# A change to a kernel

A Trainium2 kernel in raw Bass. Each change is traced through the code before it is run; then its result is given, and at the end why.

## The inputs

From the reference program:

~~~python
D_MODEL = 1024
BATCH = 1
SEQ = 1024
DEPTH = 1
CHUNK = 64
N_MEM = 256
EPS = 1e-6
GDN_HEADS = 4
GDN_DK = 128
GDN_DV = 128
CONV_K = 4
DSA_HEADS = 8
DSA_HD = 64
IDX_HEADS = 16
IDX_HD = 64
TOPK_MAX = 256
XA_HEADS = 4
XA_HD = 128
D_FF = ((8 * D_MODEL + 3 * 256 - 1) // (3 * 256)) * 256
GDN_KEY_DIM = GDN_HEADS * GDN_DK
GDN_VAL_DIM = GDN_HEADS * GDN_DV
GDN_CONV_CH = 2 * GDN_KEY_DIM + GDN_VAL_DIM
DSA_DIM = DSA_HEADS * DSA_HD
IDX_Q_DIM = IDX_HEADS * IDX_HD
IN_SPLITS = (GDN_CONV_CH, GDN_VAL_DIM, GDN_HEADS, GDN_HEADS,
             DSA_DIM, DSA_DIM, DSA_DIM, IDX_Q_DIM, IDX_HD, IDX_HEADS)
D_IN = GDN_CONV_CH + GDN_VAL_DIM + 2 * GDN_HEADS + 3 * DSA_DIM + IDX_Q_DIM + IDX_HD + IDX_HEADS
D_MIX = GDN_VAL_DIM + DSA_DIM
XA_DIM = XA_HEADS * XA_HD
kernel_name = "hybrid_gdn_dsa_memxattn_block"
_drawn_inputs = setup_inputs
def setup_inputs(seed: int = 0) -> dict:
    key = jax.random.key(seed)
    ks = jax.random.split(key, 24)
    f32 = jnp.float32
    def dense(k, fan_in, fan_out):
        return jax.random.normal(k, (DEPTH, fan_in, fan_out), f32) * fan_in ** -0.5
    def gain(k, n):
        return 1.0 + 0.02 * jax.random.normal(k, (DEPTH, n), f32)
    x = jax.random.normal(ks[0], (BATCH, SEQ, D_MODEL), f32)
    mem = jax.random.normal(ks[1], (BATCH, N_MEM, D_MODEL), f32)
    dt = jnp.exp(jax.random.uniform(ks[6], (DEPTH, GDN_HEADS), f32, np.log(1e-3), np.log(1e-1)))
    return {
        "x": x,
        "mem": mem,
        "g_mix": gain(ks[2], D_MODEL),
        "w_in": dense(ks[3], D_MODEL, D_IN),
        "conv_w": jax.random.normal(ks[4], (DEPTH, CONV_K, GDN_CONV_CH), f32) * CONV_K ** -0.5,
        "a_log": jnp.log(jax.random.uniform(ks[5], (DEPTH, GDN_HEADS), f32, 1.0, 16.0)),
        "dt_bias": dt + jnp.log(-jnp.expm1(-dt)),
        "g_gdn_out": gain(ks[7], GDN_DV),
        "g_q_dsa": gain(ks[8], DSA_HD),
        "g_k_dsa": gain(ks[9], DSA_HD),
        "w_out": dense(ks[10], D_MIX, D_MODEL),
        "g_xattn": gain(ks[11], D_MODEL),
        "g_mem": gain(ks[12], D_MODEL),
        "w_xq": dense(ks[13], D_MODEL, XA_DIM),
        "w_xkv": dense(ks[14], D_MODEL, 2 * XA_DIM),
        "g_xq": gain(ks[15], XA_HD),
        "g_xk": gain(ks[16], XA_HD),
        "w_xo": dense(ks[17], XA_DIM, D_MODEL),
        "g_ffn": gain(ks[18], D_MODEL),
        "w_gu": dense(ks[19], D_MODEL, 2 * D_FF),
        "w_down": dense(ks[20], D_FF, D_MODEL),
    }
def setup_inputs(seed=0):
    import zlib
    import numpy as np
    out = dict(_drawn_inputs(seed))
    spreads = {}
    factors = {'g_gdn_out': 6.555,
     'g_q_dsa': 8.0,
     'g_k_dsa': 8.0,
     'g_xattn': 8.0,
     'g_mem': 8.0,
     'g_xq': 8.0,
     'g_xk': 8.0,
     'g_ffn': 4.264}
    for name, (base, spread) in spreads.items():
        noise = np.random.default_rng([zlib.crc32(name.encode()), seed]).standard_normal(out[name].shape)
        drawn = base * np.exp(spread * noise) if base else spread * noise
        out[name] = __import__('jax').numpy.asarray(drawn.astype(out[name].dtype))
    for name, factor in factors.items():
        out[name] = (out[name] * factor).astype(out[name].dtype)
    return out
~~~

## The kernel

This version passes the check below. Parts that the changes do not touch are left out, as marked.

~~~python
from contextlib import ExitStack
import concourse.bass as bass
from concourse import mybir
F32 = mybir.dt.float32
F32R = mybir.dt.float32r
ALU = mybir.AluOpType
ACT = mybir.ActivationFunctionType
AX = mybir.AxisListType.X
P = 128
SEQ, D, N_MEM = 1024, 1024, 256
CHUNK = 64
KT = D // P
TT = SEQ // P
BANK = 512
HALVES = SEQ // BANK
EPS = 1e-6
GH, GD = 4, 128
# ... lines 18 to 31 left out
RING = 3
class Steps:
    def __init__(self, sem, names):
        self.sem, self.names, self.n = sem, list(names), 0
        self.at = {x: i + 1 for i, x in enumerate(self.names)}
    def value(self, name, rnd=0):
        return rnd * len(self.names) + self.at[name]
    def mark(self, ins, name, rnd=0):
        self.n += 1
        assert self.n == self.value(name, rnd), (name, rnd, self.n)
        ins.then_inc(self.sem, 1)
        return ins
    def wait(self, eng, name, rnd=0):
        eng.wait_ge(self.sem, self.value(name, rnd))
def chunks(n):
    return [(c, min(BANK, n - c)) for c in range(0, n, BANK)]
def build_layer(nc, x, mem, g_mix, w_in, conv_w, a_log, dt_bias, g_gdn_out, g_q_dsa, g_k_dsa, w_out,
                g_xattn, g_mem, w_xq, w_xkv, g_xq, g_xk, w_xo, g_ffn, w_gu, w_down, out):
    ctx = ExitStack()
    with ctx:
        base = (nc.sbuf_base + 63) // 64 * 64
        def at(name, shape, kb, dt=F32):
            return nc.alloc_sbuf_tensor_at(name, shape, dt, offset=base + int(kb * KB))
        def sem(name):
            return ctx.enter_context(nc.semaphore(name))
        def steps(name, names):
            return Steps(sem(name), names)
        ps = ctx.enter_context(nc.psum_tensor("ps", [P, 8, BANK], F32))
        z_dram = nc.dram_tensor("z_spill", (GH, P, SEQ), F32, kind="Internal").ap()
        d_dram = nc.dram_tensor("dsa_spill", (12, P, SEQ), F32, kind="Internal").ap()
        cur = [0.0]
        def small(name, cols):
            t = at(name, [P, cols], cur[0])
            cur[0] += (cols * 4 + 31) // 32 * 32 / KB
            return t
        ident = small("ident", P)
        Ublk = small("Ublk", P)
        Mblk = small("Mblk", P)
        Us = small("Us", CHUNK)
        Ms = small("Ms", CHUNK)
# ... lines 72 to 78 stand in the diff
        ones1 = small("ones1", 2)
        zero1 = small("zero1", 2)
        eps_t = small("eps_t", 2)
        wba = small("wba", TT * 24)
        top8 = small("top8", 16)
        ss = small("ss", 128)
        sd = small("sd", 128)
        rs = small("rs", 128)
        beta = small("beta", 32)
        gdec = small("gdec", 32)
        nbed = small("nbed", 32)
        erem = small("erem", 32)
        lastb = small("lastb", 64)
        gtmp = small("gtmp", 32 * 4)
# ... lines 93 to 100 stand in the diff
        WR = at("WR", [P, RING, 1024], 20)
        WS = at("WS", [P, RING, 2, 1024], 32, F32R)
        HS = at("HS", [P, 2, KT, SEQ], 56, F32R)
        X = at("X", [P, TT, D], 120)
# ... lines 105 to 111 left out
        QKV = at("QKV", [P, 12, SEQ], 120)
# ... lines 113 to 119 left out
        TTm = at("TTm", [P, 2, BANK], 88)
        QKm = at("QKm", [P, 2, BANK], 92)
        nkbd = at("nkbd", [P, 8 * P], 96)
        Tm = at("Tm", [P, BANK], 100)
        Xm = at("Xm", [P, BANK], 102)
        Ym = at("Ym", [P, BANK], 104)
        Am = at("Am", [P, BANK], 106)
        gam = at("gam", [P, 2, BANK], 108)
        gMU = at("gMU", [P, 2, BANK], 112)
        S = at("S", [P, 2, BANK], 116)
# ... lines 130 to 136 stand in the diff
        vtok = at("vtok", [P, TT, BANK], 56)
        sqd = at("sqd", [P, 8, SEQ], 72)
        PT = at("PT", [P, 2, SEQ], 72)
        dtok = at("dtok", [P, BANK], 80)
# ... lines 141 to 166 left out
        N_OUT = len(units)
# ... lines 168 to 174 left out
        N_FF = len(units)
# ... lines 176 to 201 left out
        met = sem("met")
        meetings = [0, 0, 0]
        def meet(i, eng):
            meetings[i] += 1
            eng.drain().then_inc(met, 1)
            eng.wait_ge(met, 3 * meetings[i])
# ... lines 208 to 217 left out
                    sem(f"{tag}_{x}") for x in ("ss", "sd", "rs", "xn", "tr", "hi", "lo"))
        def dst_of(m, part, t, j):
            return m.dst[:, part, 4 * j:4 * j + 4, t * P:(t + 1) * P]
        def blocks(bank):
            return ps[:, bank, :].rearrange("p (k c) -> p k c", c=P)
        def norm_act(act, m):
# ... lines 224 to 227 left out
            for t in range(m.n):
# ... lines 229 to 231 left out
                act.activation(junk[:, t % 2, :], m.X[:, t, :], ACT.Square,
                               accum_out=ss[:, t:t + 1]).then_inc(m.ss, 1)
                act.wait_ge(m.ss, t + 1)
                act.activation(sd[:, t:t + 1], ss[:, t:t + 1], ACT.Sqrt, bias=eps_t[:, 0:1],
                               scale=1.0 / D).then_inc(m.sd, 1)
# ... lines 237 to 323 left out
        norm1 = Norm("n1", X, TT, HS, lambda e, t: e.wait_ge(x_in[t // 2], 16))
        norm_m = Norm("nm", M0, 2, MS, lambda e, t: e.wait_ge(m_in, 16))
        m_in = sem("mem_in")
        norm2 = Norm("n2", X, TT, HS, lambda e, t: e.wait_ge(down_add, 16 * 3 + 2 * t + 2))
        norm3 = Norm("n3", X, TT, HS, lambda e, t: e.wait_ge(down_add, 16 * 5 + 2 * t + 2))
        LV = range(1, 6)
        g0p = steps("g0_pe", ["stat", "sums"] + [f"bc{e}" for e in range(16)])
        g0a = steps("g0_act", ["beta", "abs", "exp", "ln", "ea"] + [f"sq{u}" for u in range(8)]
                    + ["sd", "ed", "erem", "last"])
# ... lines 333 to 351 stand in the diff
        heads = [(t, h) for t in range(TT) for h in range(SH)]
        ptc = [0]
        for t, h in heads:
            ptc.append(ptc[-1] + len(chunks((t + 1) * P)))
# ... lines 356 to 366 left out
        f_sil, f_prod, f_hi, f_lo = sem("ff_silu"), sem("ff_prod"), sem("ff_hi"), sem("ff_lo")
        out_sem = sem("out_stored")
        def bc(ap, shape):
# ... lines 370 to 387 stand in the diff
            def load(n, view=None, split_at=None):
                if n >= RING:
                    sp.wait_ge(w_split, n + 1 - RING)
# ... lines 391 to 395 left out
                elif N_OUT <= n < N_KV or n >= N_XO:
                    sp.dma_start(WR[:, slot, :], units[n]).then_inc(landed[slot], 16)
                else:
                    sp.dma_start(WR[:, slot, :].rearrange("p (k c) -> p k c", c=P), units[n]).then_inc(landed[slot], 16)
            xv = x[0].rearrange("(t p) d -> p t d", p=P)
            for i in range(4):
                sp.dma_start(X[:, 2 * i:2 * i + 2, :], xv[:, 2 * i:2 * i + 2, :]).then_inc(x_in[i], 16)
                if i == 0:
                    sp.dma_start(gB[:, :], g_mix[0:1, :].to_broadcast([P, D])).then_inc(gB_in, 16)
            sp.dma_start(stage[0:48, :], conv_w[0].rearrange("k (u p) -> (k u) p", p=P)).then_inc(row_in, 16)
            for r, g, n in ((48, g_gdn_out, P), (49, g_q_dsa, SD), (50, g_k_dsa, SD), (51, g_xq, P), (52, g_xk, P)):
                for c in range(0, P, n):
                    sp.dma_start(stage[r:r + 1, c:c + n], g[0:1, :]).then_inc(row_in, 16)
            sp.dma_start(dtB[:, :], dt_bias[0:1, :].to_broadcast([P, 4])).then_inc(row_in, 16)
            sp.dma_start(alB[:, :], a_log[0:1, :].to_broadcast([P, 4])).then_inc(row_in, 16)
            for n in range(N_OUT + 2 * RING):
# ... lines 412 to 424 stand in the diff
            sp.dma_start(X[:, :, :], xv).then_inc(xr_in, 16)
            sp.wait_ge(hs_lo, 8)
            sp.dma_start(M0[:, :, :], mem[0].rearrange("(t p) d -> p t d", p=P)).then_inc(m_in, 16)
            for n in range(N_OUT + 2 * RING, N_KV + 2 * RING):
                load(n)
            sp.wait_ge(norm_m.xn, 2)
            sp.dma_start(gB[:, :], g_xattn[0:1, :].to_broadcast([P, D])).then_inc(gB_in, 16)
            for n in range(N_KV + 2 * RING, N_XQ + 2 * RING):
                load(n)
            sp.wait_ge(norm2.xn, TT)
            sp.dma_start(gB[:, :], g_ffn[0:1, :].to_broadcast([P, D])).then_inc(gB_in, 16)
            for n in range(N_XQ + 2 * RING, N_FF):
                load(n)
            with sp.Fori(0, FFG) as g:
                for j in range(PER):
                    slot = (N_FF + j) % RING
                    sp.wait_ge(w_split, g * PER + (N_FF + j + 1 - RING))
# ... lines 442 to 445 left out
                    else:
                        sp.dma_start(WR[:, slot, :], w_dn0[bass.ds(g * 256 + (j - 4) * P, P), :]).then_inc(landed[slot], 16)
# ... lines 448 to 452 left out
        def _(pool):
# ... lines 454 to 477 left out
            def split_of(n):
                free = None
                if n >= RING:
                    kind, count = freed[n - RING]
                    free = (unit_done, count) if kind == "up" else (down_out, 16 * count)
                split(n, n % RING, landed_at[n], free, KT * N_SMALL if n == 0 else 1024)
# ... lines 484 to 501 left out
                    step(pool.memset(lev, 1.0))
                    select(lev, [[-2 * w, nb], [0, w]], -w, 1)
                    select(lev, [[2 * w, nb], [0, w]], 2 * w - 1, -1)
# ... lines 505 to 511 stand in the diff
                for j in range(PER):
                    slot = (N_FF + j) % RING
                    if j == 0:
# ... lines 515 to 523 left out
        gO, gQ, gK, gXQ, gXK = (cols_t[:, c:c + 1] for c in (48, 53, 50, 54, 52))
# ... lines 525 to 528 left out
        def rows_of(c):
            r0 = CHUNK * (c % 2)
            return c // 4, slice(r0, r0 + CHUNK), r0, 4 * ((c % 4) // 2)
        @block.tensor
        def _(pe):
# ... lines 534 to 547 left out
            for a in range(8):
                pe.wait_ge(qi_ev, a + 1)
                for i in range(PER_A):
                    e = a * PER_A + i
                    _, j, t, c, w = entries[e]
# ... lines 553 to 569 left out
            g0d.wait(pe, "g")
# ... lines 571 to 573 left out
            g0d.wait(pe, "rq")
            for e in range(16):
                u, half = e // 2, e % 2
                if e >= 4:
                    g0d.wait(pe, f"n{e - 4}")
# ... lines 579 to 584 left out
            def per_unit(b, fn):
                for ul in range(8):
                    for par in range(2):
# ... lines 588 to 596 stand in the diff
                    for src, b0 in ((4, 0), (8, 2)):
                        for tl in range(2):
                            tok = slice((2 * b + tl) * P, (2 * b + tl + 1) * P)
# ... lines 600 to 607 stand in the diff
                            c = slice(c0, c0 + CHUNK)
                            return pe.matmul(ps[r, bank, ul * CHUNK:(ul + 1) * CHUNK], QKV[:, 4 + ul % 4, c],
                                             QKV[:, src + ul % 4, c], start=True, stop=True)
# ... lines 611 to 620 stand in the diff
                            col = 8 * b + 4 * j + q
# ... lines 622 to 648 stand in the diff
                            c = slice(ul * CHUNK, (ul + 1) * CHUNK)
                            mm = pe.matmul(ps[:, 2 + par, c], nkbd[r, ul * P:(ul + 1) * P], TTm[r, B, c],
# ... lines 651 to 683 stand in the diff
                sp_.mark(mm, "s", c)
                for h in range(4):
                    mm = pe.matmul(ps[r, 5, h * P:(h + 1) * P], QKm[r, B, (u0 + h) * CHUNK:(u0 + h + 1) * CHUNK],
# ... lines 687 to 707 stand in the diff
                    pe.wait_ge(v_ev, t - 1)
# ... lines 709 to 714 stand in the diff
                if e >= 4:
                    d0d.wait(pe, f"n{e - 4}")
                for q in range(4):
# ... lines 718 to 880 left out
        def _(act):
# ... lines 882 to 937 left out
            for v in range(16):
# ... lines 939 to 947 left out
                act.dma_start(z_dram[v] if v < 4 else d_dram[v - 4], cacc[:, v % 2, :]).then_inc(spilled[v % 2], 16)
# ... lines 949 to 952 left out
            g0d.wait(act, "z")
            g0a.mark(act.activation(gtmp[:, 32:64], gtmp[:, 0:32], ACT.Abs), "abs")
            g0a.wait(act, "abs")
            g0a.mark(act.activation(gtmp[:, 32:64], gtmp[:, 32:64], ACT.Exp, scale=-1.0), "exp")
            g0a.wait(act, "exp")
# ... lines 958 to 961 left out
            g0p.wait(act, "stat")
            g0a.mark(act.activation(sd[:, 0:64], ps[:, 4, 0:64], ACT.Sqrt, bias=eps_t[:, 0:1]), "sd")
            g0p.wait(act, "sums")
            g0a.mark(act.activation(gtmp[:, 96:128], ps[:, 5, 0:32], ACT.Exp), "ed")
# ... lines 966 to 1021 stand in the diff
                n = (t + 1) * P
                act.wait_ge(mx, i + 1)
                if h == 0 and t >= 2:
                    act.wait_ge(drp, t - 1)
                act.activation(L[:, i % 3, 0:n], L[:, i % 3, 0:n], ACT.Exp, bias=sm8[:, i % 4:i % 4 + 1],
                               accum_out=sm8[:, 8 + 8 * (t % 2) + h:9 + 8 * (t % 2) + h]).then_inc(ex, 1)
            def pt_of(i):
# ... lines 1029 to 1031 left out
                for k, (c, w) in enumerate(chunks((t + 1) * P)):
                    act.wait_ge(ptr, ptc[i] + k + 1)
                    act.activation(PT[:, i % 2, c:c + w], ps[:, 4 + (ptc[i] + k) % 2, 0:w], ACT.Copy).then_inc(pte, 1)
            N = len(heads)
            def y_tile(t):
                act.wait_ge(dtr, t + 1)
                act.activation(yB[:, :, t * P:(t + 1) * P], blocks(6 + t % 2), ACT.Copy).then_inc(dyb, 1)
# ... lines 1039 to 1051 left out
            for a in range(8):
                n = N_KV + a
                act.wait_ge(unit_done, ups[n] + 1)
                dst = kX if a < 4 else vX
# ... lines 1056 to 1075 left out
            def xprobs(t):
# ... lines 1077 to 1079 left out
                for h in range(4):
                    act.activation(Pb[:, t % 2, h * N_MEM:(h + 1) * N_MEM],
                                   ps[:, 2 * (t % 2) + h // 2, (h % 2) * N_MEM:(h % 2 + 1) * N_MEM], ACT.Exp,
                                   bias=sm8[:, 4 * (t % 2) + h:4 * (t % 2) + h + 1],
                                   accum_out=sm8[:, 8 + 4 * (t % 2) + h:9 + 4 * (t % 2) + h]).then_inc(xex, 1)
# ... lines 1085 to 1116 left out
        def _(dve):
# ... lines 1118 to 1137 left out
            def top_rounds(count):
                for i in range(taken[0], min(taken[0] + count, len(PAIRS) * ROUNDS)):
                    ts = PAIRS[i // ROUNDS]
                    for k, t in enumerate(ts):
                        if i:
                            dve.wait_ge(topk, 4 * i - 1 + k)
                        dve.max(top8[:, 8 * k:8 * k + 8], score[:, EOFF[t]:EOFF[t + 1]]).then_inc(topk, 1)
                    for k, t in enumerate(ts):
                        dve.wait_ge(topk, 4 * i + 1 + k)
                        s = score[:, EOFF[t]:EOFF[t + 1]]
                        dve.match_replace(s, top8[:, 8 * k:8 * k + 8], s, TAKEN).then_inc(topk, 1)
                    taken[0] = i + 1
# ... lines 1150 to 1168 left out
            g0d.wait(dve, "max")
            g0a.wait(dve, "ln")
            g0d.mark(dve.tensor_tensor(gtmp[:, 64:96], gtmp[:, 64:96], gtmp[:, 32:64], ALU.add), "sp")
            g0d.wait(dve, "sp")
            g0a.wait(dve, "ea")
            g0d.mark(dve.scalar_tensor_tensor(th(gdec), th(gtmp, 64), -1.0, bc(alB[:, :].unsqueeze(1), [P, TT, 4]),
                                              ALU.mult, ALU.mult), "g")
            g0a.wait(dve, "sd")
            g0d.mark(dve.reciprocal(rs[:, 0:64], sd[:, 0:64]), "rs")
            g0d.wait(dve, "rs")
            g0d.mark(dve.tensor_scalar(rs[:, 0:32], rs[:, 0:32], GD ** -0.5, None, ALU.mult), "rq")
            g0a.wait(dve, "ed")
            g0d.mark(dve.scalar_tensor_tensor(nbed[:, :], gtmp[:, 96:128], -1.0, beta[:, :], ALU.mult, ALU.mult), "nbed")
            for e in range(16):
                u, c = e // 2, slice((e % 2) * BANK, (e % 2 + 1) * BANK)
                g0p.wait(dve, f"bc{e}")
                g0d.mark(dve.tensor_tensor(QKV[:, u, c], QKV[:, u, c], ps[:, e % 4, :], ALU.mult), f"n{e}")
            dve.wait_ge(consts, 2)
            clink(dve.scalar_tensor_tensor(negdist[:, :], negdist[:, :], -1.0, negdist[:, :], ALU.mult, ALU.min))
            clink(dve.memset(negdist[0:CHUNK, SEQ - CHUNK:SEQ], -BIG))
            meet(2, dve)
            def v4(t, c0=0):
# ... lines 1191 to 1200 stand in the diff
                        gp.wait(dve, "w1", b - 1)
                    for tl in range(2):
                        sc = slice(8 * b + 4 * tl, 8 * b + 4 * tl + 4)
                        gp.wait(dve, f"k{tl}", b)
                        for dst, by, name in ((nkbd[:, tl * BANK:(tl + 1) * BANK], nbed, "nk"),
                                              (kdec[:, B, tl * BANK:(tl + 1) * BANK], erem, "kd")):
                            gd.mark(dve.tensor_tensor(v4(dst), v4(ps[:, tl, :]), bc(by[:, sc].unsqueeze(2), [P, 4, P]),
                                                      ALU.mult), f"{name}{tl}", b)
                    for tl in range(2):
                        sc = slice(8 * b + 4 * tl, 8 * b + 4 * tl + 4)
# ... lines 1211 to 1287 stand in the diff
                u, c = e // 2, slice((e % 2) * BANK, (e % 2 + 1) * BANK)
                d0p.wait(dve, f"bc{e}")
                d0d.mark(dve.scalar_tensor_tensor(qk[:, u, c], qk[:, u, c], gQ if u < 4 else gK, ps[:, e % 4, :],
                                                  ALU.mult, ALU.mult), f"n{e}")
# ... lines 1292 to 1300 left out
            def out_tile(t):
                dve.wait_ge(pvs, SH * (t + 1))
                sums = sm8[:, 8 + 8 * (t % 2):16 + 8 * (t % 2)]
                dve.reciprocal(sm8[:, 24:32], sums).then_inc(drp, 1)
# ... lines 1305 to 1307 left out
                dve.tensor_tensor(dtok[:, :].rearrange("p (h c) -> p h c", c=SD),
                                  ps[:, 6 + t % 2, :].rearrange("p (h c) -> p h c", c=SD),
                                  bc(sm8[:, 24:32].unsqueeze(2), [P, SH, SD]), ALU.mult).then_inc(dnd, 1)
# ... lines 1311 to 1410 left out
~~~

## The check

Each version is built for the chip and then run in the instruction-level simulator with its race detector on. The run must end, and the outputs must be finite and agree with the reference within bounds. A version can fail by a data race, a semaphore race, a deadlock, NaN or inf, wrong values, a read of memory that it has not written, or a refusal by the build. The simulator fills memory that was never written with NaN and refuses most reads of bytes that still belong to an earlier tile.

## Change 1, to the kernel above

~~~diff
--- before.py
+++ after.py
@@ -72,7 +72,6 @@
         I64 = small("I64", CHUNK)
         Lev = small("Lev", 6 * CHUNK)
         negdist = small("negdist", SEQ)
-        g_at = cur[0]
         gB = small("gB", D)
         half_ones = small("half_ones", 2 * P)
         blk2 = small("blk2", 2)
@@ -93,8 +92,6 @@
         dtB = small("dtB", 4)
         alB = small("alB", 4)
         sm8 = small("sm8", 64)
-        zs = small("zs", BANK)
-        gj = small("gj", P)
         stage = small("stage", P)
         cols_t = small("cols_t", 56)
         assert cur[0] <= 20, cur[0]
@@ -130,7 +127,8 @@
         yA = at("yA", [P, 4, SEQ], 186)
         Sl = at("Sl", [P, BANK], 202)
         vn = at("vn", [P, BANK], 204)
-        otok = at("otok", [P, 2, BANK], g_at)
+        osq = at("osq", [P, 4, SEQ], 56)
+        zS = at("zS", [P, 4, SEQ], 104)
         qk = at("qk", [P, 8, SEQ], 120)
         vraw = at("vraw", [P, 4, SEQ], 152)
         yB = at("yB", [P, 4, SEQ], 152)
@@ -333,19 +331,21 @@
         g0d = steps("g0_dve", ["z", "max", "sp", "g", "rs", "rq", "nbed"] + [f"n{e}" for e in range(16)])
         gp = steps("gdn_pe", ["k0", "k1", "v0", "v1", "GQ", "diff", "db0", "db1", "x0"]
                    + [f"{x}{s}" for s in LV for x in (("y", "zt", "z") if s < 5 else ("y", "zt"))] + ["w0", "w1"])
-        gd = steps("gdn_dve", ["nk0", "kd0", "nk1", "kd1", "vb0", "vb1", "gM", "gU", "bM", "A1", "Q1", "A",
-                               "Q", "qd0", "qd1", "X0", "T0", "TT0"]
-                   + [f"{x}{s}" for s in LV for x in (("X", "TT", "T") if s < 5 else ("X", "TT"))])
+        gd = steps("gdn_dve", ["nk0", "kd0", "nk1", "kd1", "vb0", "vb1", "A1", "Q1", "qd0", "qd1", "TT0"]
+                   + [f"{x}{s}" for s in LV for x in (("TT", "T") if s < 5 else ("TT",))])
         ga = steps("gdn_act", ["gA", "gQ", "e0", "e1"] + [f"y{s}" for s in LV] + ["w0", "w1"])
-        sp_ = steps("scan_pe", ["v", "s", "o"])
-        sd_ = steps("scan_dve", ["vn", "S", "Sl"])
-        sa_ = sem("scan_act")
-        tp, td, ta = (steps("gpost_pe", ["tr"]), steps("gpost_dve", ["r", "on", "y"]),
-                      steps("gpost_act", ["q0", "q1", "q2", "q3", "sd"]))
+        gl = steps("gdn_pool", ["gM", "gU", "bM", "A", "Q", "X0", "T0"] + [f"X{s}" for s in LV])
+        sp_, sd_ = steps("scan_pe", ["v", "s", "o"]), steps("scan_dve", ["S"])
+        sa_, sl_ = steps("scan_act", ["vn", "ot"]), steps("scan_pool", ["Sl"])
+        tp = steps("gpost_pe", [f"tr{i}" for i in range(TT)])
+        td = steps("gpost_dve", [f"s{h}" for h in range(4)] + ["r"] + [f"on{h}" for h in range(4)]
+                   + [f"y{i}" for i in range(TT)])
+        ta = steps("gpost_act", [f"q{h}" for h in range(4)] + ["sd"])
         z_in = sem("z_in")
         qk_in = [sem(f"qk_in{i}") for i in range(3)]
         d0p = steps("d0_pe", ["stat"] + [f"bc{e}" for e in range(16)])
-        d0a = steps("d0_act", [f"sq{u}" for u in range(8)] + ["sd"])
+        QK_ORDER = [4, 5, 6, 7, 0, 1, 2, 3]
+        d0a = steps("d0_act", [f"sq{u}" for u in QK_ORDER] + ["sd"])
         d0d = steps("d0_dve", ["rs"] + [f"n{e}" for e in range(16)])
         v_tr, v_ev = sem("v_tr"), sem("v_ev")
         lg, Lw, mx, ex, ptr, pte, pvs = (sem("dsa_" + x) for x in ("lg", "L", "max", "exp", "ptr", "pt", "pv"))
@@ -370,18 +370,19 @@
             return ap.to_broadcast(shape)
         def unit_b(t, c0, n):
             return t[:, c0:c0 + n].unsqueeze(2)
+        PREP = ["in", "gq", "mask", "decay", "x0"] + [f"{x}{s}" for s in LV for x in "yz"] + ["w"]
+        def gdn_order(prep, scan_v, scan_s):
+            for part in PREP:
+                prep(0, part)
+            for c in range(SEQ // CHUNK):
+                parts = PREP[4 * (c % 4):4 * (c % 4) + 4] if c // 4 < 3 else []
+                scan_v(c)
+                for part in parts[:2]:
+                    prep(c // 4 + 1, part)
+                scan_s(c)
+                for part in parts[2:]:
+                    prep(c // 4 + 1, part)
         MEET_GDN, MEET_DSA = 3, 5
-        def gdn_order(prep, scan, post):
-            for s in range(9):
-                prep(0, s)
-            for c in range(SEQ // CHUNK):
-                scan(c)
-                if c // 4 < 3:
-                    for s in ((0, 1), (2, 3), (4, 5), (6, 7, 8))[c % 4]:
-                        prep(c // 4 + 1, s)
-                if c % 2 == 0 and c:
-                    post(c // 2 - 1)
-            post(TT - 1)
         block = ctx.enter_context(nc.Block())
         @block.sync
         def _(sp):
@@ -412,13 +413,11 @@
                 load(n)
             for s in spilled:
                 sp.wait_ge(s, 16 * 8)
-            for t in range(TT):
-                if t:
-                    td.wait(sp, "y", t - 1)
-                sp.dma_start(zs[:, :].rearrange("p (h c) -> p h c", c=P),
-                             z_dram[:, :, t * P:(t + 1) * P].rearrange("h p c -> p h c")).then_inc(z_in, 16)
             sp.wait_ge(met, 3 * MEET_GDN)
-            for i, dst in enumerate((qk[:, 0:4, :], qk[:, 4:8, :], vraw[:, :, :])):
+            sp.dma_start(zS[:, :, :], z_dram.rearrange("u p c -> p u c")).then_inc(z_in, 16)
+            for i, dst in ((2, vraw[:, :, :]), (1, qk[:, 4:8, :]), (0, qk[:, 0:4, :])):
+                if i == 0:
+                    tp.wait(sp, f"tr{TT - 1}")
                 sp.dma_start(dst, d_dram[4 * i:4 * i + 4].rearrange("u p c -> p u c")).then_inc(qk_in[i], 16)
             sp.dma_start(gB[:, :], g_mem[0:1, :].to_broadcast([P, D])).then_inc(gB_in, 16)
             sp.wait_ge(met, 3 * MEET_DSA)
@@ -505,7 +504,54 @@
             step(pool.iota(negdist[:, :], pattern=[[-1, SEQ]], base=SEQ - P, channel_multiplier=1,
                            allow_small_or_imprecise_dtypes=True))
             pool.drain().then_inc(consts, 1)
-            for n in range(RING, N_FF):
+            for n in range(RING, N_OUT + RING):
+                split_of(n)
+            def v8(ap):
+                return ap.rearrange("p (u c) -> p u c", c=CHUNK)
+            def mask_of(m):
+                return bc(m.unsqueeze(1), [P, 8, CHUNK])
+            def prep(b, part):
+                B = b % 2
+                if part == "in":
+                    if b:
+                        gp.wait(pool, "w1", b - 1)
+                    else:
+                        g0d.wait(pool, "g")
+                        g0a.wait(pool, "beta")
+                    for dst, by, m, name in ((gMU[:, 0, :], gdec, Ms, "gM"), (gMU[:, 1, :], gdec, Us, "gU"),
+                                             (Xm[:, :], beta, Ms, "bM")):
+                        if b == 0 and name == "gM":
+                            pool.wait_ge(met, 3 * 2)
+                        gl.mark(pool.tensor_tensor(v8(dst), bc(by[:, 8 * b:8 * b + 8].unsqueeze(2), [P, 8, CHUNK]),
+                                                   mask_of(m[:, :]), ALU.mult), name, b)
+                elif part == "mask":
+                    gd.wait(pool, "A1", b)
+                    gl.wait(pool, "bM", b)
+                    gl.mark(pool.tensor_tensor(Am[:, :], Am[:, :], Xm[:, :], ALU.mult), "A", b)
+                    gd.wait(pool, "Q1", b)
+                    gl.mark(pool.tensor_tensor(v8(QKm[:, B, :]), v8(QKm[:, B, :]), mask_of(Us[:, :]), ALU.mult), "Q", b)
+                    gl.wait(pool, "A", b)
+                    gl.mark(pool.tensor_tensor(v8(Xm[:, :]), v8(Am[:, :]), mask_of(Lev[:, 0:CHUNK]), ALU.mult), "X0", b)
+                    gl.wait(pool, "X0", b)
+                    gl.mark(pool.tensor_tensor(v8(Tm[:, :]), mask_of(I64[:, :]), v8(Xm[:, :]), ALU.subtract), "T0", b)
+                elif part[0] == "z" or part == "decay":
+                    s = 1 if part == "decay" else int(part[1]) + 1
+                    if s > 5:
+                        return
+                    if s <= 2:
+                        gd.wait(pool, "qd1", b)
+                    else:
+                        gp.wait(pool, f"y{s - 2}", b)
+                    gl.mark(pool.tensor_tensor(v8(gam[:, s % 2, :]), v8(Am[:, :]),
+                                               mask_of(Lev[:, s * CHUNK:(s + 1) * CHUNK]), ALU.mult), f"X{s}", b)
+            def scan_s(c):
+                l0 = 32 * ((c + 1) % 2) + 4 * (min(c + 1, 15) // 2)
+                sd_.wait(pool, "S", c)
+                sl_.mark(pool.tensor_tensor(Sl[:, :].rearrange("p (h c) -> p h c", c=P),
+                                            S[:, (c + 1) % 2, :].rearrange("p (h c) -> p h c", c=P),
+                                            bc(lastb[:, l0:l0 + 4].unsqueeze(2), [P, 4, P]), ALU.mult), "Sl", c)
+            gdn_order(prep, lambda c: None, scan_s)
+            for n in range(N_OUT + RING, N_FF):
                 split_of(n)
             land0 = [have[i] for i in range(RING)]
             with pool.Fori(0, FFG) as g:
@@ -588,9 +634,9 @@
                         r = slice(CHUNK * par, CHUNK * par + CHUNK)
                         mm = fn(ul, par, r)
                 return mm
-            def prep(b, stage_no):
+            def prep(b, part):
                 B = b % 2
-                if stage_no == 0:
+                if part == "in":
                     if b:
                         gd.wait(pe, "TT5", b - 1)
                         ga.wait(pe, "w1", b - 1)
@@ -600,8 +646,8 @@
                             for h in range(4):
                                 mm = pe.transpose(ps[:, b0 + tl, h * P:(h + 1) * P], QKV[:, src + h, tok], ident[:, :])
                             gp.mark(mm, ("k" if src == 4 else "v") + str(tl), b)
-                elif stage_no == 1:
-                    gd.wait(pe, "vb1", b)
+                elif part == "gq":
+                    gd.wait(pe, "kd1", b)
                     def gq(bank, src):
                         def fn(ul, par, r):
                             c0 = (2 * b + ul // 4) * P + par * CHUNK
@@ -611,10 +657,11 @@
                         return fn
                     per_unit(b, gq(0, 4))
                     gp.mark(per_unit(b, gq(1, 0)), "GQ", b)
-                    gd.wait(pe, "gU", b)
+                    gd.wait(pe, "vb1", b)
+                    gl.wait(pe, "gU", b)
                     pe.matmul(ps[:, 2, :], Ublk[:, :], gMU[:, 0, :], start=True, stop=True)
                     gp.mark(pe.matmul(ps[:, 3, :], Mblk[:, :], gMU[:, 1, :], start=True, stop=True), "diff", b)
-                elif stage_no == 2:
+                elif part == "decay":
                     ga.wait(pe, "gQ", b)
                     for j in range(2):
                         for q in range(4):
@@ -622,27 +669,30 @@
                             mm = pe.matmul(ps[:, 2 + j, q * P:(q + 1) * P], bc(gdec[:, col:col + 1], [P, P]),
                                            Ublk[:, :], start=True, stop=True)
                         gp.mark(mm, f"db{j}", b)
-                    gd.wait(pe, "X0", b)
+                elif part == "x0":
+                    gl.wait(pe, "X0", b)
                     gp.mark(per_unit(b, lambda ul, par, r: pe.matmul(
                         ps[r, 0, ul * CHUNK:(ul + 1) * CHUNK], Xm[r, ul * CHUNK:(ul + 1) * CHUNK], I64[r, :],
                         start=True, stop=True)), "x0", b)
-                elif stage_no < 8:
-                    s = stage_no - 2
-                    gd.wait(pe, f"X{s}", b)
+                elif part[0] in "yz":
+                    s = int(part[1])
                     def tri(bank, lhs, rhs):
                         return per_unit(b, lambda ul, par, r: pe.matmul(
                             ps[r, bank, ul * CHUNK:(ul + 1) * CHUNK], lhs[r, ul * CHUNK:(ul + 1) * CHUNK],
                             rhs[r, ul * CHUNK:(ul + 1) * CHUNK], start=True, stop=True))
-                    gp.mark(tri(0, Xm[:, :], TTm[:, B, :]), f"y{s}", b)
-                    ga.wait(pe, f"y{s}", b)
-                    gp.mark(tri(1, Tm[:, :], Ym[:, :]), f"zt{s}", b)
-                    if s < 5:
-                        if s == 1:
-                            ga.wait(pe, "e0", b)
-                        gp.mark(tri(2, Ym[:, :], Tm[:, :]), f"z{s}", b)
-                else:
+                    if part[0] == "y":
+                        gl.wait(pe, f"X{s}", b)
+                        gd.wait(pe, f"TT{s - 1}", b)
+                        gp.mark(tri(0, gam[:, s % 2, :], TTm[:, B, :]), f"y{s}", b)
+                    else:
+                        ga.wait(pe, f"y{s}", b)
+                        if s > 1:
+                            gd.wait(pe, f"T{s - 1}", b)
+                        gp.mark(tri(1, Tm[:, :], Ym[:, :]), f"zt{s}", b)
+                        if s < 5:
+                            gp.mark(tri(2, Ym[:, :], Tm[:, :]), f"z{s}", b)
+                elif part == "w":
                     gd.wait(pe, "TT5", b)
-                    ga.wait(pe, "e1", b)
                     for ul in range(8):
                         for par in range(2):
                             r = slice(CHUNK * par, CHUNK * par + CHUNK)
@@ -651,33 +701,36 @@
                                            start=True, stop=True)
                             if ul == 7:
                                 gp.mark(mm, f"w{par}", b)
-            def scan(c):
+            def scan_v(c):
                 b, r, r0, u0 = rows_of(c)
                 B = b % 2
                 if c % 4 == 0:
                     ga.wait(pe, "w1", b)
                     gd.wait(pe, "TT5", b)
+                    gl.wait(pe, "X5", b)
                 if c:
-                    sd_.wait(pe, "S", c - 1)
-                    pe.wait_ge(sa_, c)
-                n = 4 if c == 0 else 8
-                k = 0
+                    sa_.wait(pe, "vn", c - 1)
                 for h in range(4):
                     mm = pe.matmul(ps[r, 4, h * P:(h + 1) * P], TTm[r, B, (u0 + h) * CHUNK:(u0 + h + 1) * CHUNK],
                                    vb[r, B, (u0 + h) * P:(u0 + h + 1) * P], start=(h == 0), stop=(c == 0 and h == 3),
                                    skip_group_check=True)
                 if c:
+                    sd_.wait(pe, "S", c - 1)
                     for h in range(4):
                         w0 = 8 * r0 + (u0 + h) * CHUNK
                         mm = pe.matmul(ps[r, 4, h * P:(h + 1) * P], wTt[:, B, w0:w0 + CHUNK],
                                        S[:, c % 2, h * P:(h + 1) * P], start=False, stop=(h == 3), skip_group_check=True)
                 sp_.mark(mm, "v", c)
                 if c:
+                    sa_.wait(pe, "ot", c - 1)
                     for h in range(4):
                         w0 = (u0 + h) * P + r0
                         pe.matmul(ps[r, 5, h * P:(h + 1) * P], qdec[:, B, w0:w0 + CHUNK],
                                   S[:, c % 2, h * P:(h + 1) * P], start=(h == 0), stop=False, skip_group_check=True)
-                sd_.wait(pe, "vn", c)
+            def scan_s(c):
+                b, r, r0, u0 = rows_of(c)
+                B = b % 2
+                sa_.wait(pe, "vn", c)
                 for h in range(4):
                     mm = pe.matmul(ps[:, 6, h * P:(h + 1) * P], kdec[r, B, (u0 + h) * P:(u0 + h + 1) * P],
                                    vn[r, h * P:(h + 1) * P], start=True, stop=True)
@@ -687,21 +740,15 @@
                                    vn[r, h * P:(h + 1) * P], start=(c == 0 and h == 0), stop=(h == 3),
                                    skip_group_check=True)
                 sp_.mark(mm, "o", c)
-            def post(t):
-                td.wait(pe, "on", t)
-                if t:
-                    td.wait(pe, "y", t - 1)
+            gdn_order(prep, scan_v, scan_s)
+            meet(0, pe)
+            for t in range(TT):
+                td.wait(pe, "on3")
+                if t >= 4:
+                    td.wait(pe, f"y{t - 4}")
                 for h in range(4):
-                    mm = pe.transpose(ps[:, 7, h * P:(h + 1) * P], otok[:, t % 2, h * P:(h + 1) * P], ident[:, :])
-                tp.mark(mm, "tr", t)
-            gdn_order(prep, scan, post)
-            meet(0, pe)
-            for u in range(8):
-                d0a.wait(pe, f"sq{u}")
-                for t in range(TT):
-                    c = 2 * (u * TT + t)
-                    mm = pe.matmul(ps[:, 4, c:c + 2], sqd[:, u, t * P:(t + 1) * P], blk2[:, :], start=True, stop=True)
-            d0p.mark(mm, "stat")
+                    mm = pe.transpose(ps[:, t % 4, h * P:(h + 1) * P], QKV[:, h, t * P:(t + 1) * P], ident[:, :])
+                tp.mark(mm, f"tr{t}")
             pe.wait_ge(qk_in[2], 16)
             for t in range(TT):
                 if t >= 2:
@@ -709,6 +756,12 @@
                 for a in range(4):
                     mm = pe.transpose(ps[:, 6 + t % 2, a * P:(a + 1) * P], vraw[:, a, t * P:(t + 1) * P], ident[:, :])
                 mm.then_inc(v_tr, 1)
+            for u in QK_ORDER:
+                d0a.wait(pe, f"sq{u}")
+                for t in range(TT):
+                    c = 2 * (u * TT + t)
+                    mm = pe.matmul(ps[:, 4, c:c + 2], sqd[:, u, t * P:(t + 1) * P], blk2[:, :], start=True, stop=True)
+            d0p.mark(mm, "stat")
             d0d.wait(pe, "rs")
             for e in range(16):
                 u, half = e // 2, e % 2
@@ -966,56 +1019,55 @@
             g0a.mark(act.activation(erem[:, :], ps[:, 5, 32:64], ACT.Exp), "erem")
             g0a.mark(act.activation(lastb[:, :], ps[:, 5, 64:128], ACT.Exp), "last")
             meet(1, act)
-            def prep(b, stage_no):
+            def prep(b, part):
                 B = b % 2
-                if stage_no == 1:
+                if part == "gq":
                     if b:
-                        gd.wait(act, "qd1", b - 1)
+                        gp.wait(act, "w1", b - 1)
                     gp.wait(act, "diff", b)
                     ga.mark(act.activation(gam[:, 0, :], ps[:, 2, :], ACT.Exp), "gA", b)
                     ga.mark(act.activation(gam[:, 1, :], ps[:, 3, :], ACT.Exp), "gQ", b)
-                elif stage_no == 2:
+                elif part == "decay":
                     gd.wait(act, "Q1", b)
                     for j in range(2):
                         gp.wait(act, f"db{j}", b)
                         ga.mark(act.activation(gam[:, j, :], ps[:, 2 + j, :], ACT.Exp), f"e{j}", b)
-                elif 3 <= stage_no < 8:
-                    s = stage_no - 2
-                    gp.wait(act, f"y{s}", b)
-                    ga.mark(act.activation(Ym[:, :], ps[:, 0, :], ACT.Copy), f"y{s}", b)
-                elif stage_no == 8:
+                elif part[0] == "y":
+                    gp.wait(act, part, b)
+                    ga.mark(act.activation(Ym[:, :], ps[:, 0, :], ACT.Copy), part, b)
+                elif part == "w":
                     if b >= 2:
                         sp_.wait(act, "o", 4 * (b - 1) - 1)
                     for j in range(2):
                         gp.wait(act, f"w{j}", b)
                         ga.mark(act.activation(wTt[:, B, j * BANK:(j + 1) * BANK], ps[:, 2 + j, :], ACT.Copy),
                                 f"w{j}", b)
-            def scan(c):
-                _, r, _, _ = rows_of(c)
-                t = c // 2
+            def scan_v(c):
+                r = rows_of(c)[1]
+                sp_.wait(act, "v", c)
+                sa_.mark(act.activation(vn[r, :], ps[r, 4, :], ACT.Copy), "vn", c)
+            def scan_s(c):
+                r, t = rows_of(c)[1], c // 2
                 sp_.wait(act, "o", c)
-                if t >= 2:
-                    tp.wait(act, "tr", t - 2)
-                act.activation(otok[r, t % 2, :], ps[r, 5, :], ACT.Copy).then_inc(sa_, 1)
-            def post(t):
-                act.wait_ge(sa_, 2 * t + 2)
-                if t:
-                    td.wait(act, "r", t - 1)
-                for h in range(4):
-                    ta.mark(act.activation(gj[:, :], otok[:, t % 2, h * P:(h + 1) * P], ACT.Square,
-                                           accum_out=ss[:, h:h + 1]), f"q{h}", t)
-                    ta.wait(act, f"q{h}", t)
-                ta.mark(act.activation(sd[:, 0:4], ss[:, 0:4], ACT.Sqrt, bias=eps_t[:, 0:1], scale=1.0 / GD), "sd", t)
-            gdn_order(prep, scan, post)
+                if c % 4 == 0:
+                    gd.wait(act, "qd1", c // 4)
+                sa_.mark(act.activation(QKV[r, 0:4, t * P:(t + 1) * P],
+                                        ps[r, 5, :].rearrange("p (h c) -> p h c", c=P), ACT.Copy), "ot", c)
+            gdn_order(prep, scan_v, scan_s)
             meet(1, act)
-            for u in range(8):
+            for h in range(4):
+                ta.mark(act.activation(osq[:, h, :], QKV[:, h, :], ACT.Square), f"q{h}")
+            td.wait(act, "s3")
+            ta.mark(act.activation(sd[:, 0:32], ss[:, 0:32], ACT.Sqrt, bias=eps_t[:, 0:1], scale=1.0 / GD), "sd")
+            for t in range(TT):
+                act.wait_ge(v_tr, t + 1)
+                act.activation(vtok[:, t, :], ps[:, 6 + t % 2, :], ACT.Copy).then_inc(v_ev, 1)
+            for u in QK_ORDER:
                 act.wait_ge(qk_in[u // 4], 16)
                 d0a.mark(act.activation(sqd[:, u, :], qk[:, u, :], ACT.Square), f"sq{u}")
             d0p.wait(act, "stat")
+            td.wait(act, "r")
             d0a.mark(act.activation(sd[:, 0:128], ps[:, 4, 0:128], ACT.Sqrt, bias=eps_t[:, 0:1], scale=1.0 / SD), "sd")
-            for t in range(TT):
-                act.wait_ge(v_tr, t + 1)
-                act.activation(vtok[:, t, :], ps[:, 6 + t % 2, :], ACT.Copy).then_inc(v_ev, 1)
             meet(1, act)
             def exp_of(i):
                 t, h = heads[i]
@@ -1191,10 +1243,9 @@
                 return t[:, c0:c0 + 4 * P].rearrange("p (h c) -> p h c", c=P)
             def v8(ap):
                 return ap.rearrange("p (u c) -> p u c", c=CHUNK)
-            def prep(b, stage_no):
+            def prep(b, part):
                 B = b % 2
-                u8 = slice(8 * b, 8 * b + 8)
-                if stage_no == 0:
+                if part == "in":
                     if b >= 2:
                         sp_.wait(dve, "o", 4 * (b - 1) - 1)
                     if b:
@@ -1211,77 +1262,63 @@
                         gp.wait(dve, f"v{tl}", b)
                         gd.mark(dve.tensor_tensor(v4(vb[:, B, tl * BANK:(tl + 1) * BANK]), v4(ps[:, 2 + tl, :]),
                                                   bc(beta[:, sc].unsqueeze(2), [P, 4, P]), ALU.mult), f"vb{tl}", b)
-                    for dst, by, m, name in ((gMU[:, 0, :], gdec, Ms, "gM"), (gMU[:, 1, :], gdec, Us, "gU"),
-                                             (Xm[:, :], beta, Ms, "bM")):
-                        gd.mark(dve.tensor_tensor(v8(dst), bc(by[:, u8].unsqueeze(2), [P, 8, CHUNK]),
-                                                  bc(m[:, :].unsqueeze(1), [P, 8, CHUNK]), ALU.mult), name, b)
-                elif stage_no == 1:
+                elif part == "mask":
                     gp.wait(dve, "GQ", b)
                     ga.wait(dve, "gA", b)
+                    gl.wait(dve, "bM", b)
                     gd.mark(dve.tensor_tensor(Am[:, :], ps[:, 0, :], gam[:, 0, :], ALU.mult), "A1", b)
                     ga.wait(dve, "gQ", b)
                     gd.mark(dve.tensor_tensor(QKm[:, B, :], ps[:, 1, :], gam[:, 1, :], ALU.mult), "Q1", b)
-                    gd.wait(dve, "A1", b)
-                    gd.mark(dve.tensor_tensor(Am[:, :], Am[:, :], Xm[:, :], ALU.mult), "A", b)
-                    gd.wait(dve, "Q1", b)
-                    gd.mark(dve.tensor_tensor(v8(QKm[:, B, :]), v8(QKm[:, B, :]),
-                                              bc(Us[:, :].unsqueeze(1), [P, 8, CHUNK]), ALU.mult), "Q", b)
-                elif stage_no == 2:
-                    gd.wait(dve, "Q", b)
+                elif part == "decay":
                     for j in range(2):
                         ga.wait(dve, f"e{j}", b)
                         tok = slice((2 * b + j) * P, (2 * b + j + 1) * P)
                         gd.mark(dve.tensor_tensor(v4(qdec[:, B, j * BANK:(j + 1) * BANK]), QKV[:, 0:4, tok],
                                                   v4(gam[:, j, :]), ALU.mult), f"qd{j}", b)
-                    gd.mark(dve.tensor_tensor(v8(Xm[:, :]), v8(Am[:, :]),
-                                              bc(Lev[:, 0:CHUNK].unsqueeze(1), [P, 8, CHUNK]), ALU.mult), "X0", b)
-                    gd.wait(dve, "X0", b)
-                    gd.mark(dve.tensor_tensor(v8(Tm[:, :]), bc(I64[:, :].unsqueeze(1), [P, 8, CHUNK]), v8(Xm[:, :]),
-                                              ALU.subtract), "T0", b)
+                elif part == "x0":
                     gp.wait(dve, "x0", b)
                     gd.mark(dve.tensor_tensor(v8(TTm[:, B, :]), bc(I64[:, :].unsqueeze(1), [P, 8, CHUNK]),
                                               v8(ps[:, 0, :]), ALU.subtract), "TT0", b)
-                elif stage_no < 8:
-                    s = stage_no - 2
-                    gd.wait(dve, "TT0" if s == 1 else f"T{s - 1}", b)
-                    gd.mark(dve.tensor_tensor(v8(Xm[:, :]), v8(Am[:, :]),
-                                              bc(Lev[:, s * CHUNK:(s + 1) * CHUNK].unsqueeze(1), [P, 8, CHUNK]),
-                                              ALU.mult), f"X{s}", b)
-                    gd.wait(dve, f"X{s}", b)
+                elif part[0] == "z":
+                    s = int(part[1])
                     gp.wait(dve, f"zt{s}", b)
+                    gd.wait(dve, f"TT{s - 1}", b)
                     gd.mark(dve.tensor_tensor(TTm[:, B, :], TTm[:, B, :], ps[:, 1, :], ALU.subtract), f"TT{s}", b)
                     if s < 5:
                         gp.wait(dve, f"z{s}", b)
+                        gl.wait(dve, "T0", b)
+                        if s > 1:
+                            gd.wait(dve, f"T{s - 1}", b)
                         gd.mark(dve.tensor_tensor(Tm[:, :], Tm[:, :], ps[:, 2, :], ALU.subtract), f"T{s}", b)
-            def scan(c):
-                _, r, _, _ = rows_of(c)
-                sp_.wait(dve, "v", c)
-                sd_.mark(dve.tensor_copy(vn[r, :], ps[r, 4, :]), "vn", c)
+                    top_rounds(1)
+            def scan_v(c):
+                pass
+            def scan_s(c):
                 sp_.wait(dve, "s", c)
                 new = S[:, (c + 1) % 2, :]
                 if c:
-                    sd_.wait(dve, "Sl", c - 1)
+                    sl_.wait(dve, "Sl", c - 1)
                     sd_.mark(dve.tensor_tensor(new, Sl[:, :], ps[:, 6, :], ALU.add), "S", c)
                 else:
                     sd_.mark(dve.tensor_copy(new, ps[:, 6, :]), "S", c)
-                sd_.wait(dve, "S", c)
-                l0 = 32 * ((c + 1) % 2) + 4 * (min(c + 1, 15) // 2)
-                sd_.mark(dve.tensor_tensor(v4(Sl), new.rearrange("p (h c) -> p h c", c=P),
-                                           bc(lastb[:, l0:l0 + 4].unsqueeze(2), [P, 4, P]), ALU.mult), "Sl", c)
-                top_rounds(2)
-            def post(t):
-                ta.wait(dve, "sd", t)
-                td.mark(dve.reciprocal(rs[:, 0:4], sd[:, 0:4]), "r", t)
-                td.wait(dve, "r", t)
-                o = otok[:, t % 2, :].rearrange("p (h c) -> p h c", c=P)
-                td.mark(dve.tensor_tensor(o, o, bc(rs[:, 0:4].unsqueeze(2), [P, 4, P]), ALU.mult), "on", t)
-                tp.wait(dve, "tr", t)
-                dve.wait_ge(z_in, 16 * (t + 1))
-                td.mark(dve.scalar_tensor_tensor(yA[:, :, t * P:(t + 1) * P], v4(ps[:, 7, :]), gO, v4(zs),
-                                                 ALU.mult, ALU.mult), "y", t)
-            gdn_order(prep, scan, post)
+            gdn_order(prep, scan_v, scan_s)
             top_rounds(len(PAIRS) * ROUNDS)
             meet(2, dve)
+            for h in range(4):
+                ta.wait(dve, f"q{h}")
+                td.mark(dve.tensor_reduce(ss[:, 8 * h:8 * h + 8], osq[:, h, :].rearrange("p (t c) -> p t c", c=P),
+                                          AX, ALU.add), f"s{h}")
+            ta.wait(dve, "sd")
+            td.mark(dve.reciprocal(rs[:, 0:32], sd[:, 0:32]), "r")
+            td.wait(dve, "r")
+            for h in range(4):
+                o = QKV[:, h, :].rearrange("p (t c) -> p t c", c=P)
+                td.mark(dve.tensor_tensor(o, o, bc(rs[:, 8 * h:8 * h + 8].unsqueeze(2), [P, TT, P]), ALU.mult), f"on{h}")
+            dve.wait_ge(z_in, 16)
+            for t in range(TT):
+                tp.wait(dve, f"tr{t}")
+                td.mark(dve.scalar_tensor_tensor(yA[:, :, t * P:(t + 1) * P], blocks(t % 4), gO,
+                                                 zS[:, :, t * P:(t + 1) * P], ALU.mult, ALU.mult), f"y{t}")
             d0a.wait(dve, "sd")
             d0d.mark(dve.reciprocal(rs[:, :], sd[:, :]), "rs")
             for e in range(16):
~~~

### Trace

1. Hunks in order.
- Allocation: drops `g_at`, `zs`, `gj`, `otok`. Adds `osq` (4 × 1024 × 4 B = 16 KiB at 56..72 KiB) and `zS` (16 KiB at 104..120).
- Steps: pool gets `gl` and `sl_`; `sd_` keeps only `S`; `sa_` becomes `vn`,`ot`; `tp`,`td`,`ta` become single-round; `QK_ORDER` is new.
- `gdn_order`: 16 prep parts, scan split into `scan_v`/`scan_s`, no `post`.
- sync: one `zS` load; vraw, k, q loads in that order.
- pool: splits to `N_OUT + RING`, then masks, X levels and `Sl`, then the other splits.
- PE, ACT, DVE: prep renamed; X levels move to `gam`; `vn` is copied by ACT; outputs go to QKV[0:4]; normalisation runs after the meeting.

2. Do marks match their lists? `PREP` is in, gq, mask, decay, x0, y1, z1 … y5, z5, w: 5 + 10 + 1 = 16, and c%4 = 0..3 takes four each.
DVE marks nk0 kd0 nk1 kd1 vb0 vb1, A1 Q1, qd0 qd1, TT0, TT1 T1 … TT5, as `gd` lists.
Pool marks gM gU bM, A Q X0 T0, X1 (decay), X2..X5 (z1..z4), and z5 gives s = 6 and returns. That equals `gl`.
PE marks k0 k1 v0 v1 GQ diff db0 db1 x0, then y, zt, z, then w0 w1. ACT's `ga` agrees too. No assertion fires.

3. Do the moved splits starve a load? Sync's first loads reach n = N_OUT+2·RING-1, which waits `w_split` ≥ N_OUT+RING. Pool's first loop ends at n = N_OUT+RING-1, so it supplies exactly that many. Its last `split_of` needs the freeing of unit N_OUT-1. The `freed` entries are left out; by its index that unit belongs to the input projection, ahead of the GDN.

4. Does pool overwrite HS too early? `gMU` at 112 lies inside HS (56..120). `pool.wait_ge(met, 3 * 2)` stands before the first gM, so the writes follow two meetings. All pool operands are SBUF; none is PSUM.

5. Does `gam` serve two uses safely? X1 goes to gam[1] and X2 to gam[0], both after `gd.wait(pool, "qd1", b)`. X3, X4, X5 wait y1, y2, y3, the last PE readers of the same half. Next batch, ACT's gA waits `gp.wait(act, "w1", b - 1)`, after y5. The reuse holds.

6. Xm, Am, Tm. Pool's A waits A1 and bM; X0 waits A; T0 waits X0, with explicit same-engine waits, as the Trainium skill's GPSIMD page asks where cores cross. DVE's A1(b) overwrites Am after `gl.wait(dve, "bM", b)`, which follows X5(b-1). PE's zt1 reads Tm after waiting X1, which is marked after T0. DVE's T1 waits T0 and z1. All ordered.

7. PSUM banks 0..3 in prep. GQ takes banks 0,1 after kd1; diff takes 2,3 after vb1. x0 writes bank 0 after X0, which follows A1's read. y1 waits TT0. z1 writes bank 2 after ACT's y1, which follows e0 and e1 in `ga`. w writes 2,3 after TT5. The removed waits on e0 and e1 are covered by later values of the same semaphore.

8. Scan, c = 0, 1, 15. At c = 0 bank 4 is written and copied to vn[0:64] by ACT, s goes to bank 6, S[1] is copied out, and pool scales S[1] into Sl. At c = 1 PE waits vn(0), S(0), ot(0) before banks 4, 6, 5 are reused; DVE waits Sl(0) and writes S[0]. ACT's ot overwrites q of tile c//2 after `gd.wait(act, "qd1", c // 4)`, and GQ finished before A1. At c = 15 DVE waits Sl(14) and writes S[:, 0, :]; pool's `scan_s(15)` waits S(15) and then reads S[:, 0, :].

9. Deadlock? Every engine walks one order. X{s} is produced in z{s-1}, before y{s}; ACT's w for b = 2 waits o(3) during c = 7; DVE's `in` for b = 2 waits o(3) at c = 4. No wait points forward.

10. Post phase. ACT q0..q3 → DVE s0..s3 → ACT sd → DVE r, on0..on3 → PE tr{t} → DVE y{t}. tr4 waits y0, so banks 0..3 rotate. `vtok` shares 56..72 with `osq`, but ACT has waited s3. `sqd` ends at 72 + 32 = 104, where `zS` starts. The `d0a` sd write waits r. The q load over QKV[0:4] waits tr7. ss and rs are both indexed 8h + t, so values agree. The argument order of `tensor_reduce` cannot be checked from the printed lines.

11. What does `zS` replace? Bytes 104..120 hold Ym, Am, gam, gMU and S; S is 2 × 512 × 4 B = 4 KiB at 116..120. The write is guarded by `sp.wait_ge(met, 3 * MEET_GDN)`, that is met ≥ 9. `meetings = [0, 0, 0]` and `meet(0, pe)`, `meet(1, act)`, `meet(2, dve)` show three parties. Pool is not one of them, yet it now reads and writes this region.

12. Is each last pool access ordered before the meeting? X5 of b = 3 is: PE waits it for y5. X5's read of Am is covered with it, and the gMU writes by gU.
The last `Sl` is different. `gdn_order(prep, lambda c: None, scan_s)` runs c up to 15, and `scan_s` has no guard; `min(c + 1, 15)` even clips its index. The only wait on `sl_` is `sl_.wait(dve, "Sl", c - 1)`, at most Sl(14). Nobody waits Sl(15).

13. Could another chain reach sync? After Sl(15) pool continues with `split_of(N_OUT + RING)`, raising `w_split`. Sync next waits on that value in load N_OUT+2·RING, which stands after the `zS` DMA. The `spilled` waits concern ACT's DMAs. Hence Sl(15)'s read of S[:, 0, :] (116..118) and the DMA's write of zS[:, 3, :] (116..120) both follow S(15), with nothing between them. The remaining `top_rounds` on DVE may delay the meeting, but a delay is not an order.

14. Weighing: marks, banks, values and progress close on the printed lines. The open place is pool's final, useless `Sl` at c = 15 against the `zS` load, since the meeting leaves pool out. The missing edge is there on every schedule, so the race detector should report it, as a pool read of S against a DMA write. Doubt remains only if the detector judges by actual overlap in time. Forecast: a data race.

Verdict before the run: it fails with a data race (chance of passing: 12 in 100).

### Result

The version failed with a data race.

~~~text
RaceCondition: Single-core race (core 0)
WRITE(zS_112) without proper synchronization with prior op READ(S_107) which is Pool instruction #210, but this WRITE is only synchronized with Pool instructions through #209. The current op is SDMA packets on HWDGE queue of SP (qSPDynamicHW) engines 0,1,2,3,4,5,6,7,8,9,10,11,12,13,14,15 (#59 on engine 0).
Prior Instruction I-796 :  PL TensorTensor wait:S[scan_dve]>=16 out=[dt.float32@Sl_109_set:[[512, 128], [1, 512]]] in=[dt.float32@S_107_set:[[1024, 128], [1, 512]], dt.float32@lastb_72_set+28:[[64, 128], [1, 4], [0, 128]]] op=AluOpType.mult  update:S[scan_pool]++1
Current Instruction I-239 :  SP DMACopy wait:S[met]>=9 out=[dt.float32@zS_112_set:[[4096, 128], [1024, 4], [1, 1024]]] in=[dt.float32@z_spill_set:[[1024, 128], [131072, 4], [1, 1024]]] queue=qSPDynamicHW mode=Copy oob_is_err=True cce_op=AluOpType.bypass single_packet=False ant_dge_precooked=True  update:S[z_in]+=16
~~~

## Trying a fix

Steps 12 to 14 found this: Pool #210, reading S_107 after scan_dve 16, is Sl(15); the zS_112 write waits met>=9 and is covered only through #209. Dropping the unread Sl(15) leaves Sl(14), which DVE awaits before the meeting; an extra wait would preserve useless work.

~~~diff
--- before.py
+++ after.py
@@ -546,5 +546,7 @@
                                                mask_of(Lev[:, s * CHUNK:(s + 1) * CHUNK]), ALU.mult), f"X{s}", b)
             def scan_s(c):
-                l0 = 32 * ((c + 1) % 2) + 4 * (min(c + 1, 15) // 2)
+                if c + 1 == SEQ // CHUNK:
+                    return
+                l0 = 32 * ((c + 1) % 2) + 4 * ((c + 1) // 2)
                 sd_.wait(pool, "S", c)
                 sl_.mark(pool.tensor_tensor(Sl[:, :].rearrange("p (h c) -> p h c", c=P),
~~~

Pool's last read of S becomes Sl(14), and DVE waits for it before S(15) and its meeting increment, so the zS load is ordered behind it. No wait needs a sixteenth sl_ increment, and c = 14 keeps index 7. Other Pool accesses reach the meeting through PE. The remaining risk is a fault in the later normalisation or in left-out aliases, which this stop may have hidden. A pass is likely. Chance of passing: 84 in 100.

The patched version passed the check.

The run confirms that without Sl(15) the `zS` load is ordered behind Pool's last read of `S`; the patched version was not run on a chip. The patch cures the fault and adds no wait. It gives up only a scaling that no printed line reads. Another place to mend is the sync engine, where `sl_.wait(sp, "Sl", 15)` before the `zS` load would keep that scaling; it was not tried.

## Why change 1 failed

The rule is in the code: `3 * meetings[i]` counts the drains of PE, ACT and DVE, so the meeting vouches for a Pool access only when one of those three has waited, directly or through another engine, for it or for a later Pool mark before its drain. In the passing kernel DVE computed `Sl` itself, with the same clipped index, and its drain in `meet(2, dve)` covered the last one.

On a chip the overlap is real, but it could spoil only Sl(15), which no printed line reads, and a read cannot harm the DMA's data. The reported pair is therefore a checker objection; that is not run on a chip.

The trace in hindsight. The forecast was right. Step 12 decided it, with step 11's three-party meeting and step 13's search for another chain; these three hold.

Step 3 rested on left-out `freed` entries: that unit N_OUT-1 is freed ahead of the GDN was inferred from its index. Step 10 left the argument order of `tensor_reduce` open. The patched version keeps both and passes, which settles them for the simulator. Step 14's doubt, whether the detector needs real overlap in time, is settled: the message names missing synchronization.

To carry over. When work moves to an engine that takes no part in a counted meeting, check that engine's last access to each buffer reused after it, above all a final trip whose result nobody waits for.
